# A change to a kernel

A Trainium2 kernel in Tile. Each change is traced through the code before it is run; then its result is given, and at the end why.

## The inputs

From the reference program:

~~~python
D_MODEL = 1024
BATCH = 1
SEQ = 512
DEPTH = 1
CHUNK = 64
CONV_CH = 512
CONV_WIDTH = 31
HG_HEADS = 4
HG_DK = 128
HG_DV = 128
HG_WIDTH = HG_HEADS * HG_DK
SB_HEADS = 8
SB_DH = 64
SB_WIDTH = SB_HEADS * SB_DH
N_BRANCH = 3
D_FF = 4 * D_MODEL
QBLK = 128
EPS = 1e-6
IN_SIZES = (CONV_CH, CONV_CH, HG_WIDTH, HG_WIDTH, HG_HEADS * HG_DV, HG_HEADS * HG_DV,
            SB_WIDTH, SB_WIDTH, SB_WIDTH, N_BRANCH * D_MODEL)
D_IN = int(sum(IN_SIZES))
SPLIT_IDX = [int(v) for v in np.cumsum(IN_SIZES)[:-1]]
_first_inputs = first_inputs
_narrow_inputs = first_inputs
DEPTH_2 = 2
N_HEADS = 8
HEAD_DIM = 128
D_ATTN = N_HEADS * HEAD_DIM
Q_BLOCK = 128
FORGET_BIAS = 2.0
D_RNN = D_MODEL
N_RNN_BLOCKS = 16
RNN_BLOCK = D_RNN // N_RNN_BLOCKS
CONV_WIDTH_2 = 4
LRU_C = 8.0
D_FF_2 = 2816
NORM_EPS = 1e-6
N_IN = 3 * D_ATTN + N_HEADS + 2 * D_RNN + 2 * D_MODEL
_drawn_inputs = setup_inputs
def setup_inputs(seed=0):
    out = dict(first_inputs(seed))
    for name, value in second_inputs(seed + 1).items():
        if name != "x":
            out[name + "_2"] = value
    return out
def setup_inputs(seed=0):
    import zlib
    import numpy as np
    out = dict(_drawn_inputs(seed))
    spreads = {}
    factors = {'gate_b': 4.997,
     'conv_ln_b': 3.172,
     'sb_qn_g': 4.384,
     'sb_kn_g': 3.059,
     'ffn1_norm_2': 4.953,
     'mix_norm_2': 4.656,
     'q_norm_2': 8.0,
     'k_norm_2': 8.0,
     'conv_b_2': 2.959,
     'lru_b_a_2': 8.0,
     'lru_b_x_2': 8.0,
     'ffn2_norm_2': 5.709}
    for name, (base, spread) in spreads.items():
        noise = np.random.default_rng([zlib.crc32(name.encode()), seed]).standard_normal(out[name].shape)
        drawn = base * np.exp(spread * noise) if base else spread * noise
        out[name] = __import__('jax').numpy.asarray(drawn.astype(out[name].dtype))
    for name, factor in factors.items():
        out[name] = (out[name] * factor).astype(out[name].dtype)
    return out
~~~

## The kernel

This version passes the check below. Parts that the changes do not touch are left out, as marked.

~~~python
from contextlib import ExitStack, nullcontext
import numpy as np
import concourse.bass as bass
import concourse.tile as tile
from concourse import mybir
F32 = mybir.dt.float32
F32R = mybir.dt.float32r
U8 = mybir.dt.uint8
AF = mybir.ActivationFunctionType
OP = mybir.AluOpType
AX = mybir.AxisListType
PSUM = bass.MemoryType.PSUM
DRAM = bass.MemoryType.DRAM
D, S, F1, F2 = 1024, 512, 4096, 2816
CW1, CW2 = 31, 4
EPS = 1e-6
NL = 2
MIX = 3080
MW = 1026
def _cols(name, l, kt, c0):
    return [(name, l, k, 2, c0, 256) for k in range(0, kt, 2)]
def _rows(name, l, kt, c0):
    return [(name, l, k, 1, c0, 512) for k in range(kt)]
# ... lines 24 to 47 left out
def _both(a, b):
    return [c for ab in zip(a, b) for c in ab]
BRANCHES = ((1, "w_hgrn_proj"), (0, "w_conv_proj"), (2, "w_sb_proj"))
def _plan_ffn(n, l):
    p = []
    for f in range(0, 22, 2):
        g = _cols(f"ffn{n}_w_gate_2", l, 8, f * 128)
        u = _cols(f"ffn{n}_w_up_2", l, 8, f * 128)
        p += _both(g, u)
    for m in range(0, 8, 2):
        p += _cols(f"ffn{n}_w_down_2", l, 22, m * 128)
    return p
# ... lines 60 to 89 left out
LAY, NVEC = _vec_layout()
RC, RS, RM = 3.0, 0.6, 0.4
class Build:
    def __init__(self, ctx, tc, ap):
        self.ctx, self.tc, self.nc, self.ap = ctx, tc, tc.nc, ap
        self.n = 0
        self.bg = {}
        self.tags = {}
        self.pool(ctx, "keep", x=8, h=16, y=1, p=1, sq=2, rb=2)
        self.ring = ctx.enter_context(tc.tile_pool(name="ring", bufs=4))
        self.cp = ctx.enter_context(tc.tile_pool(name="cp", bufs=1))
        self.sm = ctx.enter_context(tc.tile_pool(name="sm", bufs=1))
        self.pa = ctx.enter_context(tc.tile_pool(name="pa", bufs=4, space=PSUM))
        self.dp = ctx.enter_context(tc.tile_pool(name="dp", bufs=2, space=DRAM))
        self.tap = lambda *a: None
    def id(self, p):
        self.n += 1
        return f"{p}{self.n}"
    def pool(self, ctx, name, **tags):
        p = ctx.enter_context(self.tc.tile_pool(name=name, bufs=1))
        for tag, bufs in tags.items():
            self.tags[tag] = (p, bufs)
        return p
    def t(self, tag, dt=F32, shape=(128, 512)):
        p, bufs = self.tags[tag]
        return self.lined(p, shape, dt, tag=tag, bufs=bufs, name=self.id(tag))
    def lined(self, p, shape, dt=F32, **how):
        w, to = shape[-1], 64 if how.get("bufs", 1) % 2 else 32
        if len(shape) > 2 or w % to == 0:
            return p.tile(list(shape), dt, **how)
        return p.tile([shape[0], -(-w // to) * to], dt, **how)[:, :w]
    def small(self, w, g="m", bufs=4):
        return self.lined(self.sm, (128, w), tag=f"{g}{w}", bufs=bufs, name=self.id("m"))
    def acc(self):
        return self.pa.tile([128, 512], F32, tag="a", name=self.id("a"))
    def banks(self, ctx, **tags):
        self.px = ctx.enter_context(self.tc.tile_pool(name=self.id("px"), bufs=1, space=PSUM))
        self.pxt = tags
    def aux(self, tag="xm"):
        tag = tag if tag in self.pxt else "xh"
        return self.px.tile([128, 512], F32, tag=tag, bufs=self.pxt[tag], name=self.id(tag))
    def col(self, name, i=0, n=1):
        o, c = LAY[name]
        assert i + n <= c
        return self.cv[:, o + i:o + i + n]
    def hp(self):
        return self.tc.high_priority()
    def stream(self, name, plan):
        self.wap, self.plan, self.pos, self.off = self.ap[name], plan, 0, 0
    def w(self, *key, ordered=False):
        nc = self.nc
        ent = self.plan[self.pos]
        assert ent == key, (ent, key)
        self.pos += 1
        kt, nco = ent[3], ent[5]
        n = kt * nco
        with self.hp():
            raw = self.ring.tile([128, kt, nco], F32, tag="raw", name=self.id("raw"))
            src = self.wap[self.off:self.off + 128 * n].rearrange("(p k n) -> p k n", p=128, k=kt)
            load = nc.sync.dma_start(raw, src)
            if ordered:
                self.pin(load)
            hi = self.ring.tile([128, kt, nco], F32R, tag="hi", name=self.id("hi"))
            lo = self.ring.tile([128, kt, nco], F32R, tag="lo", name=self.id("lo"))
            nc.scalar.copy(hi, raw)
            nc.vector.tensor_tensor(lo, raw, hi.bitcast(F32), op=OP.subtract)
        self.off += 128 * n
        self.behind()
        return hi, lo
    def later(self, stream, pieces, rate):
        self.bg.setdefault(stream, [0.0, rate, []])
        self.bg[stream][1] = rate
        self.bg[stream][2] += pieces
    def behind(self, everything=False):
        for st in self.bg.values():
            st[0] = st[0] + st[1] if st[2] else 0.0
            while st[2] and (everything or st[0] >= 1.0):
                st[0] -= 1.0
                st[2].pop(0)()
    def pin(self, ins):
        self.tc.keep_in_program_order(ins)
        return ins
    def split(self, src, tag):
        hi, lo = self.t(tag, F32R), self.t(tag, F32R)
        self.nc.scalar.copy(hi, src)
        self.nc.vector.tensor_tensor(lo, src, hi.bitcast(F32), op=OP.subtract)
        return hi, lo
    def mm3(self, acc, w, x, start, stop):
        mm = self.nc.tensor.matmul
        mm(acc, w[0], x[0], start=start, stop=False)
        mm(acc, w[0], x[1], start=False, stop=False)
        mm(acc, w[1], x[0], start=False, stop=stop)
    def cols(self, accs, chunk, first, last, x):
        hi, lo = self.w(*chunk)
        k0, kt = chunk[2], chunk[3]
        for m, a in enumerate(accs):
            c = slice(m * 128, m * 128 + 128)
            for kk in range(kt):
                k = k0 + kk
                self.mm3(a, (hi[:, kk, c], lo[:, kk, c]), x[k - first], k == first, k == last)
    def pair(self, name, l, kt, c0, x):
        accs = [self.acc(), self.acc()]
        for ch in _cols(name, l, kt, c0):
            self.cols(accs, ch, 0, kt - 1, x)
        return accs
    def pairs(self, c0, c1, x):
        accs = [self.acc() for _ in range(4)]
        for a, b in zip(c0, c1):
            self.cols(accs[0:2], a, 0, len(c0) * 2 - 1, x)
            self.cols(accs[2:4], b, 0, len(c0) * 2 - 1, x)
        return accs
    def tokens(self, name, l, c0, h):
        accs = [self.acc() for _ in range(4)]
        for ch in _rows(name, l, 8, c0):
            hi, lo = self.w(*ch)
            for tt, a in enumerate(accs):
                ts = slice(tt * 128, tt * 128 + 128)
                k = ch[2]
                x = h[k]
                self.mm3(a, (x[0][:, ts], x[1][:, ts]), (hi[:, 0], lo[:, 0]), k == 0, k == 7)
        return accs
    def rows_of(self, p, scale, xt="xm"):
        ps = self.aux(xt)
        for i in range(4):
            self.nc.tensor.matmul(ps[:, i:i + 1], p[:, i * 128:i * 128 + 128], self.ones[scale][:, 0:1],
                                  start=True, stop=True)
        return ps[:, 0:4]
    def rows_of_sum(self, parts, scale, xt):
        ps = self.aux(xt)
        for n, p in enumerate(parts):
            for i in range(4):
                self.nc.tensor.matmul(ps[:, i:i + 1], p[:, i * 128:i * 128 + 128], self.ones[scale][:, 0:1],
                                      start=n == i == 0, stop=n == len(parts) - 1, skip_group_check=True)
        return ps[:, 0:4]
    def rsqrt(self, src, w, g="m"):
        nc = self.nc
        m, r = self.small(w, g), self.small(w, g)
        nc.vector.tensor_scalar(m, src, EPS, None, op0=OP.add)
        nc.gpsimd.tensor_tensor(r, m, self.mhalf[:, :w], op=OP.pow)
        return r
    def spread(self, rt, xt="xm", tr="rb", out=True):
        nc = self.nc
        ps = self.aux(xt)
        for i in range(4):
            nc.tensor.transpose(ps[:, i * 128:i * 128 + 128], rt[:, i:i + 1].to_broadcast([128, 128]), self.ident)
        if not out:
            return ps
        rb = self.t(tr)
        nc.scalar.copy(rb, ps)
        return rb
    def stats(self):
        rt = self.rsqrt(self.rows_of(self.p, 1.0 / D), 4)
        return rt, self.spread(rt)
    def square(self, x, tag="sq"):
        t = self.t(tag)
        self.nc.scalar.activation(t, x, AF.Square)
        return t
    def add_square(self, x, first):
        if first:
            self.p = self.square(x, "p")
        else:
            q = self.square(x)
            self.nc.vector.tensor_tensor(self.p, self.p, q, op=OP.add)
    def setup(self):
# ... lines 254 to 261 left out
        for v, nm in ((1.0, "one"), (1.0 / D, "oned"), (1.0 / 512, "onec"), (1.0 / 128, "onev")):
            o = self.lined(cp, (128, 128 if v in (1.0, 1.0 / 512) else 2), name=nm)
            nc.gpsimd.memset(o, v)
            self.ones[v] = o
# ... lines 266 to 268 left out
    def mod_dot(self, raw, i, out):
        return self.nc.vector.scalar_tensor_tensor(raw[:, i], raw[:, i], 0.5, self.cs, op0=OP.mult, op1=OP.mult,
                                                   accum_out=out)
    def mod_first(self, j):
        nc = self.nc
        sh, sc = self.mod[:, j:j + 1], self.mod[:, 8 + j:9 + j]
        with self.hp():
            raw = self.t("mq", shape=(128, 2, 1088))[:, :, 0:MW]
            self.pin(nc.sync.dma_start(raw, self.ap["mod_a"][j]))
            for i, o in ((1, sc), (0, sh)):
                self.pin(self.mod_dot(raw, i, o))
            nc.vector.tensor_tensor(sc, sc, self.col("norm1_g", j), op=OP.mult)
    def mod_rest(self, j, tag="mr"):
        nc = self.nc
        raw = self.t(tag, shape=(128, 1, 1088))[:, :, 0:MW]
        nc.sync.dma_start(raw, self.ap["mod_b_"][j])
        g, o = j // 4, 16 + j // 4 * 4
# ... lines 286 to 293 left out
    def warm(self, n):
        one = self.ones[1.0]
        ps = self.aux("xh")
        for _ in range(n):
            self.pin(self.nc.tensor.matmul(ps, one, one[:, None, :].to_broadcast([128, 4, 128]), start=True, stop=True))
    def heads_T(self, *a):
        with self.hp():
            return self.heads_T_(*a)
    def heads_T_(self, src, nh, dh, gain, banks=("xm", "xm")):
        nc = self.nc
        ms, m, r = [self.small(4 * nh) for _ in range(3)]
        for tt in range(4):
            sq = self.square(src[tt], "t")
            nc.vector.tensor_reduce(ms[:, tt * nh:tt * nh + nh], sq.rearrange("p (h d) -> p h d", d=dh),
                                    op=OP.add, axis=AX.X)
        nc.vector.tensor_scalar(m, ms, 1.0 / dh, EPS, op0=OP.mult, op1=OP.add)
        nc.gpsimd.tensor_tensor(r, m, self.mhalf[:, :4 * nh], op=OP.pow)
        for tt in range(4):
            y = src[tt].rearrange("p (h d) -> p h d", d=dh)
            rr = r[:, tt * nh:tt * nh + nh][:, :, None].to_broadcast([128, nh, dh])
            nc.vector.tensor_tensor(y, y, rr, op=OP.mult)
        out = []
        for j in range(4):
            ps = self.aux(banks[j % 2] if "xm" in self.pxt else "xs")
            for tt in range(4):
                nc.tensor.transpose(ps[:, tt * 128:tt * 128 + 128], src[tt][:, j * 128:j * 128 + 128], self.ident)
            o = self.t("qkT")
            nc.scalar.activation(o, ps, AF.Copy, scale=gain)
            out.append(o)
        return out
    def hgrn_levels(self, heads):
        nc = self.nc
        mm = nc.tensor.matmul
        grp = lambda a: a.rearrange("p (g t) -> p g t", g=4)
        st, res = [], []
        for q, k in heads:
            f = self.t("F")
            nc.scalar.activation(f, k, AF.Copy, scale=-1.0, bias=1.0)
            st.append((f, 0))
        tts = [self.t("F") for _ in heads]
        for n, (q, k) in enumerate(heads):
            ST = self.t("ST")
            ps = self.aux("xh")
            for i in range(4):
                s = slice(i * 128, i * 128 + 128)
                mm(ps[:, s], k[:, s], q[:, s], start=True, stop=True)
            nc.vector.tensor_tensor(grp(ST), grp(ps), self.ident[:, None, :].to_broadcast([128, 4, 128]), op=OP.mult)
            nc.vector.tensor_tensor(q, q, st[n][0], op=OP.mult)
            res.append([ST])
        for lv in range(9):
            h = 1 << lv
            nb = 256 // h
            for n, (q, k) in enumerate(heads):
                ps = self.aux("xh")
                if h <= 64:
                    for i in range(4):
                        s = slice(i * 128, i * 128 + 128)
                        mm(ps[:, i * 64:i * 64 + 64], k[:, s],
                           q[:, s].rearrange("p (n c h) -> p n c h", c=2, h=h)[:, :, 1], start=True, stop=True)
                    half = lambda a: a.rearrange("p g (n c h) -> p g n c h", c=2, h=h)[:, :, :, 1]
                    mask = half(self.lvl[:, lv:lv + 1, :]).to_broadcast([128, 4, 64 // h, h])
                    nc.vector.copy_predicated(half(grp(res[n][0])), mask,
                                              ps[:, 0:256].rearrange("p (g n h) -> p g n h", g=4, h=h))
                else:
                    so = self.t("F")
                    if h == 128:
                        mm(ps[:, 0:128], k[:, 0:128], q[:, 128:256], start=True, stop=True)
                        mm(ps[:, 128:256], k[:, 256:384], q[:, 384:512], start=True, stop=True)
                        nc.scalar.copy(so[:, :256], ps[:, :256])
                    else:
                        mm(ps[:, 0:256], k[:, 0:128], q[:, 256:512], start=True, stop=True)
                        mm(ps[:, 256:512], k[:, 128:256], q[:, 256:512], start=True, stop=True)
                        nc.scalar.copy(so, ps)
                    res[n].append(so)
                if h < 256:
                    tot, pos = st[n]
# ... lines 370 to 377 left out
        return res
    def hgrn_out(self, v, hd, ST, so1, so2):
        nc = self.nc
        mm = nc.tensor.matmul
        nv = [v[j][:, hd * 128:hd * 128 + 128] for j in range(4)]
        o = self.aux("xh")
        seq = [(0, 0, 128, ST[:, 0:128]), (0, 128, 256, so1[:, 0:128]), (0, 256, 512, so2[:, 0:256]),
# ... lines 385 to 387 left out
        for n, (j, t0, t1, r) in enumerate(seq):
            mm(o[:, t0:t1], nv[j], r, start=n == 0, stop=n == len(seq) - 1, skip_group_check=True)
        os = self.t("x")
        nc.scalar.activation(os, o, AF.Copy, scale=0.5)
# ... lines 392 to 394 left out
    def sb_part(self, qT, kT, v, hd, ii, out):
        nc = self.nc
        mm = nc.tensor.matmul
        pr = slice((hd % 2) * 64, (hd % 2) * 64 + 64)
        q, k = qT[hd // 2], kT[hd // 2]
        blk = lambda j: slice(j * 128, j * 128 + 128)
        ns = [i * 128 + 128 for i in ii]
        at = [0] + ns[:-1]
        w = sum(ns)
        z = self.aux("xs")
        for i, o, n in zip(ii, at, ns):
            mm(z[:, o:o + n], q[pr, blk(i)], k[pr, :n], start=True, stop=True)
        th, f = self.t("qe"), self.t("fk")
        nc.scalar.activation(th[:, :w], z[:, :w], AF.Tanh, scale=0.5)
# ... lines 409 to 412 left out
        P = self.t("P", shape=(128, 514))
# ... lines 414 to 430 left out
    def conv(self, up, ys, j, tap):
        nc = self.nc
        wv = self.col("conv_w", j * CW1 + tap)
        src = up[j][:, tap:tap + 512]
        if tap == 0:
            nc.scalar.activation(ys[j], src, AF.Identity, scale=wv, bias=self.col("conv_b", j))
        else:
            self.pin(nc.vector.scalar_tensor_tensor(ys[j], src, wv, ys[j], op0=OP.mult, op1=OP.add))
# ... lines 439 to 459 left out
    def silu2(self, a, tag):
        nc = self.nc
        y = self.t(tag)
        with self.hp():
            nc.scalar.activation(y, a, AF.Tanh, scale=0.5)
            nc.vector.scalar_tensor_tensor(y, y, 1.0, a, op0=OP.add, op1=OP.mult)
        return y
    def load_x(self, src):
        self.x = [self.t("x") for _ in range(8)]
        for i in range(8):
            self.nc.gpsimd.dma_start(self.x[i], src(i))
    def first_block(self):
        nc = self.nc
        src = lambda i: self.ap["xT"][i * 128:i * 128 + 128, :]
        with ExitStack() as ctx:
            fp = ctx.enter_context(self.tc.tile_pool(name="fp", bufs=1))
# ... lines 476 to 525 left out
    def first_mix(self, ctx, fp, src):
# ... lines 527 to 530 left out
        with ExitStack() as c0:
            self.pool(c0, "st1", mq=4)
            xn = [self.t("x") for _ in range(8)]
            with self.hp():
# ... lines 535 to 543 left out
                ps = self.rows_of(p, 1.0 / D)
                cr = self.t("mq", shape=(128, 2, 1088))[:, 0, 0:1024]
                cs = self.cs[:, 0:1024]
                nc.gpsimd.memset(self.cs[:, 1024:MW], 2.0)
# ... lines 548 to 555 left out
            for j in range(8):
# ... lines 557 to 559 left out
                with self.hp():
                    nc.vector.scalar_tensor_tensor(xn[j], xn[j], A, rb, op0=OP.mult, op1=OP.mult)
                    hi, lo = self.t("h", F32R), self.t("h", F32R)
                    nc.scalar.activation(hi, xn[j], AF.Identity, bias=sh)
                    nc.vector.scalar_tensor_tensor(lo, xn[j], sh, hi.bitcast(F32), op0=OP.add, op1=OP.subtract)
                h.append((hi, lo))
                for c0_, n in ((0, 4), (4, 2)):
                    hi, lo = self.w("w_in", 0, j, 1, 1280 + c0_ * 128, n * 128, ordered=True)
                    for m in range(n):
                        c = slice(m * 128, m * 128 + 128)
                        self.mm3(accs[(c0_ + m + 4) % 6], (hi[:, 0, c], lo[:, 0, c]), h[j], j == 0, j == 7)
        lb = self.col("hgrn_lb", 0, 4)
        e, mx, sm = self.small(4), self.small(4), self.small(4)
# ... lines 573 to 584 left out
        self.lvl = fp.tile([128, 8, 128], U8, name="lvl")
        for i in range(2):
            raw = self.t("qkT")
            self.pin(nc.gpsimd.dma_start(raw[:, :384 + 128 * i], self.ap["lvl"][:, i * 384:i * 512 + 384]))
            lv = self.lvl[:, 3 * i:3 + 4 * i, :].rearrange("p a b -> p (a b)")
# ... lines 590 to 593 left out
        ys = {}
        with ExitStack() as c2:
            self.pool(c2, "pa1", kf=4, qs=4, vh=4, F=4, ST=2)
            qs = [None, None, self.silu2(accs[4], "qs"), self.silu2(accs[5], "qs")]
            kf = []
            for i in range(4):
# ... lines 600 to 602 left out
                nc.vector.tensor_scalar(kk, kk, c1[:, 4 + i:5 + i], c1[:, i:i + 1], op0=OP.mult, op1=OP.add)
                kf.append(kk)
            cy = [self.t("x") for _ in range(4)]
            for y in cy:
# ... lines 607 to 611 left out
            for a in self.tokens("w_in", 0, 2048, h):
                v = self.t("vh")
                with self.hp():
                    nc.scalar.copy(v, a)
                vh.append(v)
            on = [None] * 4
            for i in (2, 3):
                on[i] = self.hgrn_out(vh, i, *sc[i])
            sc[0], sc[1] = self.hgrn_levels([(qs[0], kf[0]), (qs[1], kf[1])])
            for i in (0, 1):
                on[i] = self.hgrn_out(vh, i, *sc[i])
        self.pool(ctx, "pb1", Y=16, mr=1)
        up = []
        for c in (0, 256):
            sg = []
            for a in self.pair("w_in", 0, 8, 512 + c, h):
                s = self.t("t")
                with self.hp():
                    nc.scalar.activation(s, a, AF.Tanh, scale=0.5)
                sg.append(s)
            for i, a in enumerate(self.pair("w_in", 0, 8, c, h)):
                u = self.t("up", shape=(128, 512 + CW1 - 1))
                nc.gpsimd.memset(u[:, :CW1 - 1], 0.0)
                with self.hp():
                    nc.vector.scalar_tensor_tensor(u[:, CW1 - 1:], sg[i], 1.0, a, op0=OP.add, op1=OP.mult)
                up.append(u)
            self.later("conv", [lambda j=j, tap=tap: self.conv(up, cy, j, tap) for tap in range(CW1)
                                for j in range(len(up) - 2, len(up))], RC)
        self.later("conv", [lambda: self.conv_norm(cy)], RC)
        for n, c in enumerate((3072, 3584, 4096)):
            ts = []
            for a in self.tokens("w_in", 0, c, h):
                v = self.t(("qe", "fk", "v")[n])
                with self.hp():
                    nc.scalar.copy(v, a)
                ts.append(v)
            if n == 0:
                sc8 = self.lined(fp, (128, 1), name="sc8")
                nc.vector.tensor_scalar(sc8, self.col("sb_qn_g"), 0.125, None, op0=OP.mult)
                qT = self.heads_T(ts, 8, 64, sc8)
            elif n == 1:
                kT = self.heads_T(ts, 8, 64, self.col("sb_kn_g"))
            else:
                v = ts
        so = [self.t("sbo") for _ in range(4)]
        self.later("sb", [lambda hd=hd, ii=ii: self.sb_part(qT, kT, v, hd, ii, so[hd // 2])
                          for hd in range(8) for ii in ((0, 1), (2,), (3,))], RS)
        self.later("mod", [lambda j=j: self.mod_rest(j) for j in range(24)], RM)
        ys = {1: []}
        for c in (2560, 2816):
            for a in self.pair("w_in", 0, 8, c, h):
                g = self.silu2(a, "t")
                with self.hp():
                    nc.vector.tensor_tensor(g, g, on[len(ys[1])], op=OP.mult)
                    ys[1].append(self.split(g, "Y"))
        mg = [None] * 8
        for n, (b, wn) in enumerate(BRANCHES):
            if n == 2:
                self.behind(True)
            if n:
                with self.hp():
                    ys[b] = [self.split(s, "Y") for s in (cy if b == 0 else so)]
            for m in range(0, 8, 2):
                ga = self.pair("w_in", 0, 8, 4608 + b * 1024 + m * 128, h)
                ya = self.pair(wn, 0, 4, m * 128, ys[b])
                for i in range(2):
                    if n:
                        y = self.t("t")
                    elif m < 4:
                        y = self.t("x")
                    else:
                        y = self.t("up", shape=(128, 512 + CW1 - 1))[:, :512]
                    with self.hp():
                        bi = b * 8 + m + i
                        nc.scalar.activation(y, ga[i], AF.Tanh, scale=0.5, bias=self.col("gate_b", bi))
                        nc.vector.scalar_tensor_tensor(y, y, 1.0, ya[i], op0=OP.add, op1=OP.mult)
                        if n:
                            g = mg[m + i]
                            nc.vector.tensor_tensor(g, g, y, op=OP.add)
                        else:
                            mg[m + i] = y
        for nm, b in (("yc", 0), ("yh", 1), ("ys", 2)):
# ... lines 694 to 696 left out
    def ready(self, i, norm, spill=None):
        if i == 0:
            self.hx = []
        x = self.x[i]
        self.add_square(x, i == 0)
        y = self.t("y")
        self.nc.vector.tensor_scalar(y, x, self.col(norm, i), None, op0=OP.mult)
        self.hx.append(self.split(y, "h"))
        if spill is not None:
            self.nc.gpsimd.dma_start(spill[i * 128:i * 128 + 128, :], x)
    def ffn(self, n, l, nxt, spill=None):
        nc = self.nc
        h = self.hx
        with ExitStack() as ctx:
            self.pool(ctx, f"ffn{n}{l}", act=44, G=4)
            with self.hp():
                _, rb = self.stats()
            acts = []
            for f in range(0, 22, 2):
                accs = self.pairs(*[_cols(f"ffn{n}_w_{v}_2", l, 8, f * 128) for v in ("gate", "up")], h)
                ga, ua = accs[0:2], accs[2:4]
                for i in range(2):
                    with self.hp():
                        G, U = self.t("G"), self.t("G")
                        nc.vector.tensor_tensor(G, ga[i], rb, op=OP.mult)
                        nc.scalar.activation(G, G, AF.Silu)
                        nc.vector.tensor_tensor(U, ua[i], rb, op=OP.mult)
                        nc.vector.tensor_tensor(U, U, G, op=OP.mult)
                        acts.append(self.split(U, "act"))
            for m in range(0, 8, 2):
                for i, a in enumerate(self.pair(f"ffn{n}_w_down_2", l, 22, m * 128, acts)):
                    with self.hp():
                        x = self.x[m + i]
                        nc.vector.scalar_tensor_tensor(x, a, 0.5, x, op0=OP.mult, op1=OP.add)
                        if nxt:
                            self.ready(m + i, nxt, spill)
                        else:
                            nc.sync.dma_start(self.ap["oT"][(m + i) * 128:(m + i) * 128 + 128, :], x)
    def attn_scores(self, qT, kT, i, hd, ct, cb):
        nc = self.nc
        n = (i + 1) * 128
        ts = slice(i * 128, n)
        ps = self.aux("xs")
        nc.tensor.matmul(ps[:, :n], qT[:, ts], kT[:, :n], start=True, stop=True)
        st = self.t("s")
        s = st[:, :n]
        nc.vector.scalar_tensor_tensor(s, ps[:, :n], ct[:, i * 8 + hd:i * 8 + hd + 1], cb[:, :n],
                                       op0=OP.add, op1=OP.subtract)
        nc.gpsimd.affine_select(st[:, ts], st[:, ts], pattern=[[-1, 128]], compare_op=OP.is_ge,
                                fill=-1e30, base=0, channel_multiplier=1)
        nm, sm, ri = self.small(1, "a", 6), self.small(1, "a", 6), self.small(1, "a", 6)
        nc.vector.tensor_reduce(nm, s, op=OP.max, axis=AX.X, negate=True)
        nc.scalar.activation(s, s, AF.Exp, bias=nm, accum_out=sm)
        nc.vector.reciprocal(ri, sm)
        nc.vector.tensor_scalar(s, s, ri, None, op0=OP.mult)
        return st
    def attn_values(self, st, v, vc, i, o):
        nc = self.nc
        n = (i + 1) * 128
        pt = self.aux("xs")
        for j in range(i + 1):
            js = slice(j * 128, j * 128 + 128)
            nc.tensor.transpose(pt[:, js], st[:, js], self.ident)
        pT = self.t("pT")
        nc.scalar.copy(pT[:, :n], pt[:, :n])
        for j in range(i + 1):
            nc.tensor.matmul(o[:, i * 128:n], v[j][:, vc:vc + 128], pT[:, j * 128:j * 128 + 128],
                             start=(i == 0 and j == 0), stop=(i == 3 and j == 3), skip_group_check=True)
    def attn(self, qT, kT, v, hd0, ct, cdram):
        nc = self.nc
        out, todo = [], []
        def values(st, hd, i):
            if i == 0:
                out.append(self.aux("xh"))
            self.attn_values(st, v, (hd - hd0) * 128, i, out[-1])
            if i == 3:
                y = self.t("x")
                nc.scalar.copy(y, out[-1])
                out[-1] = y
        for hd in range(hd0, hd0 + 4):
            cb = self.t("cb")
            nc.gpsimd.dma_start(cb, cdram[hd:hd + 1, :].to_broadcast([128, 512]))
            for i in range(4):
                todo.append((self.attn_scores(qT[hd - hd0], kT[hd - hd0], i, hd, ct, cb), hd, i))
                if len(todo) > 1:
                    values(*todo.pop(0))
        values(*todo.pop(0))
        return out
    def rnn(self, xr, bd, l, hb, sp4):
        nc = self.nc
        hs = []
        for j0 in range(0, 8, 4):
            av, vv, ix = [], [], []
            for j in range(j0, j0 + 4):
                xc = self.t("xc")
                for tap in range(CW2):
                    wv = self.col(("conv_w_2", l), j * CW2 + tap)
                    src = xr[j][:, tap:tap + 512]
                    if tap == 0:
                        nc.vector.tensor_scalar(xc, src, wv, self.col(("conv_b_2", l), j), op0=OP.mult, op1=OP.add)
                    else:
                        nc.vector.scalar_tensor_tensor(xc, src, wv, xc, op0=OP.mult, op1=OP.add)
                ga, gx = self.aux("xs"), self.aux("xs")
                nc.tensor.matmul(ga, bd[0][j // 4][:, j % 4], xc, start=True, stop=True)
                nc.tensor.matmul(gx, bd[1][j // 4][:, j % 4], xc, start=True, stop=True)
                ti, th, a = self.t("abc"), self.t("abc"), self.t("hm")
                nc.scalar.activation(th, ga, AF.Tanh, scale=0.5, bias=hb[:, j:j + 1])
                nc.scalar.activation(ti, gx, AF.Tanh, scale=0.5, bias=hb[:, 8 + j:9 + j])
                nc.scalar.activation(a, th, AF.Exp, scale=sp4[:, 8 + j:9 + j], bias=sp4[:, 8 + j:9 + j])
                nc.scalar.activation(th, th, AF.Tanh, scale=sp4[:, j:j + 1], bias=sp4[:, j:j + 1])
                a2 = self.square(a, "xc")
                nc.vector.scalar_tensor_tensor(th, a2, 1.0, th, op0=OP.add, op1=OP.mult)
                nc.vector.scalar_tensor_tensor(ti, ti, 1.0, xc, op0=OP.add, op1=OP.mult)
                av.append(a)
                vv.append(th)
                ix.append(ti)
            for v in vv:
                self.pin(nc.scalar.activation(v, v, AF.Sqrt, scale=0.25))
            for a, v, i in zip(av, vv, ix):
                nc.vector.tensor_tensor(i, i, v, op=OP.mult)
                nc.vector.tensor_tensor_scan(a, a, i, 0.0, op0=OP.mult, op1=OP.add)
            hs += av
        return hs
    def decay_rates(self):
        nc = self.nc
        e = self.lined(self.cp, (128, 8 * NL), name="spe")
        m = self.lined(self.cp, (128, 8 * NL), name="spm")
        for l in range(NL):
            lam = self.col(("lru_lambda_2", l), 0, 8)
            i = nc.scalar.activation(e[:, l * 8:l * 8 + 8], lam, AF.Abs)
            if l == 0:
                self.tc.keep_in_program_order(i)
            nc.vector.tensor_scalar(m[:, l * 8:l * 8 + 8], lam, -1.0, 0.0, op0=OP.mult, op1=OP.max)
        nc.scalar.activation(e, e, AF.Exp, scale=-1.0)
        nc.scalar.activation(e, e, AF.Ln, bias=1.0)
        nc.vector.tensor_tensor(e, e, m, op=OP.add)
        self.sp4 = []
        for l in range(NL):
            t = self.lined(self.cp, (128, 16), name=f"sp{l}")
            for i, v in enumerate((4.0, -4.0)):
                nc.vector.tensor_scalar(t[:, i * 8:i * 8 + 8], e[:, l * 8:l * 8 + 8], v, None, op0=OP.mult)
            self.sp4.append(t)
    def softplus_neg(self, e, z, bias=None):
        nc = self.nc
        if bias is None:
            nc.scalar.activation(e, z, AF.Abs)
        else:
            nc.scalar.activation(e, z, AF.Abs, bias=bias)
        nc.scalar.activation(e, e, AF.Exp, scale=-1.0)
        nc.scalar.activation(e, e, AF.Ln, bias=1.0)
    def mix(self, l):
        nc = self.nc
        h = self.hx
        with ExitStack() as ctx:
            lp = ctx.enter_context(self.tc.tile_pool(name=f"lp{l}", bufs=1))
            self.pool(ctx, f"mb{l}", hm=8, t=3, bq=1, qk=5, v=6, qkT=8, cb=2, s=3, pT=2)
            with self.hp():
                rt, rb = self.stats()
            hb = self.lined(lp, (128, 32), name="hb")
            nc.vector.tensor_scalar(hb[:, 0:8], self.col(("lru_b_a_2", l), 0, 8), 0.5, None, op0=OP.mult)
            nc.vector.tensor_scalar(hb[:, 8:16], self.col(("lru_b_x_2", l), 0, 8), 0.5, None, op0=OP.mult)
            nc.vector.tensor_scalar(hb[:, 16:32], self.col(("b_mix", l), 16, 16), 0.5, None, op0=OP.mult)
            sp4 = self.sp4[l]
            qg = self.lined(lp, (128, 1), name="qg")
            nc.vector.tensor_scalar(qg, self.col(("q_norm_2", l)), 128.0 ** -0.5, None, op0=OP.mult)
            def scaled(a, tag):
                y = self.t(tag)
                with self.hp():
                    nc.vector.tensor_tensor(y, a, rb, op=OP.mult)
                return y
            ct = self.lined(lp, (128, 32), name="ct")
            cdram = self.dp.tile([8, 512], F32, name=f"cd{l}")
            with ExitStack() as c2:
                pool = self.pool(c2, f"rn{l}", bd=4, xc=3, abc=8)
                bd = []
                for nm in ("lru_w_a_2", "lru_w_x_2"):
                    b = [self.t("bd", shape=(128, 4, 128)) for _ in range(2)]
                    for hh in range(2):
                        nc.gpsimd.memset(b[hh], 0.0)
                        src = self.ap[nm][l, hh * 8:hh * 8 + 8].rearrange("(j two) c d -> two c j d", two=2)
                        nc.gpsimd.dma_start(b[hh][0:64, :, 0:64], src[0])
                        nc.gpsimd.dma_start(b[hh][64:128, :, 64:128], src[1])
                    bd.append(b)
                xr = []
                for m in range(0, 8, 2):
                    for a in self.pair("w_in_2", l, 8, MIX + m * 128, h):
                        y = scaled(a, "t")
                        u = self.lined(pool, (128, 512 + CW2 - 1), tag="xr", bufs=3, name=self.id("xr"))
                        nc.gpsimd.memset(u[:, :CW2 - 1], 0.0)
                        with self.hp():
                            nc.scalar.activation(u[:, CW2 - 1:], y, AF.Identity, bias=self.col(("b_mix", l), len(xr)))
                        xr.append(u)
                hs = self.rnn(xr, bd, l, hb, sp4)
                self.tap(f"hs{l}", hs[0])
            fa = self.acc()
            for k0 in (0, 4):
                hi, lo = self.w("w_in_2", l, k0, 4, 3072, 128)
                for k in range(4):
                    self.mm3(fa, (hi[:, k], lo[:, k]), h[k0 + k], k0 + k == 0, k0 + k == 7)
            fz, fe, fc = [self.t("s")[0:8] for _ in range(3)]
            with self.hp():
                nc.vector.tensor_tensor(fz, fa[0:8], rb[0:8], op=OP.mult)
            bf = self.col(("b_f", l))[0:8]
            self.softplus_neg(fe, fz, bf)
            nc.vector.tensor_scalar(fz, fz, bf, 0.0, op0=OP.add, op1=OP.min)
            nc.vector.tensor_tensor(fz, fz, fe, op=OP.subtract)
            nc.vector.memset(fe, 1.0)
            nc.vector.tensor_tensor_scan(fc, fe, fz, 0.0, op0=OP.mult, op1=OP.add)
            nc.gpsimd.dma_start(cdram, fc)
            ps = self.aux()
            for i in range(4):
                nc.tensor.transpose(ps[:, i * 8:i * 8 + 8], fc[:, i * 128:i * 128 + 128], self.ident[0:8, 0:8])
            nc.vector.tensor_copy(ct, ps[:, 0:32])
            self.tap(f"fc{l}", fc)
            ya = []
            for hf in range(2):
                for n in range(3):
                    bq = self.t("bq")
                    c = n * 1024 + hf * 512
                    nc.gpsimd.dma_start(bq, self.ap["brow"][l:l + 1, c:c + 512].to_broadcast([128, 512]))
                    ts = []
                    for tt, a in enumerate(self.tokens("w_in_2", l, c, h)):
                        v = self.t("v" if n == 2 else "qk")
                        with self.hp():
                            nc.vector.scalar_tensor_tensor(v, a, rt[:, tt:tt + 1], bq, op0=OP.mult, op1=OP.add)
                        ts.append(v)
                    if n == 0:
                        two = ("xm", "xm") if hf else ("xm", "xh")
                        qT = self.heads_T(ts, 4, 128, qg, two)
                    elif n == 1:
                        kT = self.heads_T(ts, 4, 128, self.col(("k_norm_2", l)), two)
                ya += self.attn(qT, kT, ts, hf * 4, ct, cdram)
                if hf == 0:
                    self.pool(ctx, f"my{l}", Y=16)
                    yr = []
                for m in range(4 * hf, 4 * hf + 4, 2):
                    for i, a in enumerate(self.pair("w_in_2", l, 8, MIX + 1024 + m * 128, h)):
                        with self.hp():
                            z, w = scaled(a, "t"), self.t("sq")
                            bz = self.col(("b_mix", l), 8 + m + i)
                            nc.vector.tensor_scalar(z, z, bz, None, op0=OP.add)
                            nc.scalar.activation(w, z, AF.Square)
                            nc.vector.tensor_scalar(w, w, 0.044715, 1.0, op0=OP.mult, op1=OP.add)
                            nc.vector.tensor_tensor(w, w, z, op=OP.mult)
                            nc.scalar.activation(w, w, AF.Tanh, scale=0.7978845608028654)
                            nc.vector.scalar_tensor_tensor(z, w, 1.0, z, op0=OP.add, op1=OP.mult)
                            nc.vector.scalar_tensor_tensor(z, z, 0.5, hs[m + i], op0=OP.mult, op1=OP.mult)
                            yr.append(self.split(z, "Y"))
            self.tap(f"yr{l}", yr[0][0].bitcast(F32))
            mg = [None] * 8
            for n, (o, wn) in enumerate(((3072, "w_o_rnn_2"), (2048, "w_o_attn_2"))):
                if n:
                    self.tap(f"ya{l}", ya[0])
                    with self.hp():
                        yh = [self.split(y, "Y") for y in ya]
                for m in range(0, 8, 2):
                    ga = self.pair("w_in_2", l, 8, MIX + o + m * 128, h)
                    yo = self.pair(wn, l, 8, m * 128, yh if n else yr)
                    for i in range(2):
                        with self.hp():
                            s = scaled(ga[i], "t" if n else "hm")
                            bi = 16 + 8 * (1 - n) + m + i
                            nc.scalar.activation(s, s, AF.Tanh, scale=0.5, bias=hb[:, bi:bi + 1])
                            nc.vector.scalar_tensor_tensor(s, s, 1.0, yo[i], op0=OP.add, op1=OP.mult)
                            if n:
                                g = mg[m + i]
                                nc.vector.tensor_tensor(g, g, s, op=OP.add)
                            else:
                                mg[m + i] = s
            with self.hp():
                mh = [self.split(y, "Y") for y in mg]
            self.load_x(lambda i: self.spill[i * 128:i * 128 + 128, :])
            x = self.x
# ... lines 970 to 974 left out
    def run(self, stop=99):
        self.setup()
        self.first_block()
        self.banks(self.ctx, xm=1, xh=1, xs=2)
        for i in range(8):
            self.tap(f"x1_{i}", self.x[i])
        for l in range(NL):
# ... lines 982 to 984 left out
            self.spill = self.dp.tile([D, S], F32, name=f"xs{l}")
# ... lines 986 to 989 left out
            for i in range(8):
                self.tap(f"xm{l}_{i}", self.x[i])
            self.ffn(2, l, ("ffn1_norm_2", l + 1) if l + 1 < NL else None)
def _pack(plan, arrs):
    out = []
    for name, l, k0, kt, c0, n in plan:
        b = arrs[name][l][k0 * 128:(k0 + kt) * 128, c0:c0 + n]
        out.append(b.reshape(kt, 128, n).transpose(1, 0, 2).reshape(-1))
    return np.concatenate(out)
def _layout(inp):
# ... lines 1000 to 1014 left out
    def put(key, m):
        o, c = LAY[key]
        vec[:m.shape[0], o:o + c] = m
    def cut(v):
        return v.reshape(-1, 128).T
# ... lines 1020 to 1045 left out
def kernel(**inputs):
# ... lines 1047 to 1050 left out
    for name, v in _layout(inputs).items():
        arrays[f"in_{name}"] = v
        ap[name] = nc.dram_tensor(f"in_{name}", v.shape, mybir.dt.from_np(v.dtype), kind="ExternalInput").ap()
    ap["oT"] = nc.dram_tensor("out_0_dram", (D, S), F32, kind="ExternalOutput").ap()
    with tile.TileContext(nc, schedule_with_timeline_sim=True) as tc, ExitStack() as ctx:
        Build(ctx, tc, ap).run()
    r = run_bass_kernel_spmd(nc, [arrays], core_ids=[0])
    return np.ascontiguousarray(r.results[0]["out_0_dram"].T).reshape(1, S, D)
~~~

## The check

Each version is built for the chip and then run in the instruction-level simulator with its race detector on. The run must end, and the outputs must be finite and agree with the reference within bounds. A version can fail by a data race, a semaphore race, a deadlock, NaN or inf, wrong values, a read of memory that it has not written, or a refusal by the build. The simulator fills memory that was never written with NaN and refuses most reads of bytes that still belong to an earlier tile. Tile gives a tile its slot at its first write; tiles of one tag take their slots in the order in which the code first writes them, while other ready work may be reordered; a deadlock over slots is found when the kernel is built.

## Change 1, to the kernel above

~~~diff
--- before.py
+++ after.py
@@ -169,8 +169,8 @@
     def pin(self, ins):
         self.tc.keep_in_program_order(ins)
         return ins
-    def split(self, src, tag):
-        hi, lo = self.t(tag, F32R), self.t(tag, F32R)
+    def split(self, src, tag, shape=(128, 512)):
+        hi, lo = self.t(tag, F32R, shape), self.t(tag, F32R, shape)
         self.nc.scalar.copy(hi, src)
         self.nc.vector.tensor_tensor(lo, src, hi.bitcast(F32), op=OP.subtract)
         return hi, lo
@@ -774,7 +774,7 @@
                 nc.scalar.copy(y, out[-1])
                 out[-1] = y
         for hd in range(hd0, hd0 + 4):
-            cb = self.t("cb")
+            cb = self.t("cb" if hd % 2 else "p")
             nc.gpsimd.dma_start(cb, cdram[hd:hd + 1, :].to_broadcast([128, 512]))
             for i in range(4):
                 todo.append((self.attn_scores(qT[hd - hd0], kT[hd - hd0], i, hd, ct, cb), hd, i))
@@ -797,8 +797,9 @@
                     else:
                         nc.vector.scalar_tensor_tensor(xc, src, wv, xc, op0=OP.mult, op1=OP.add)
                 ga, gx = self.aux("xs"), self.aux("xs")
-                nc.tensor.matmul(ga, bd[0][j // 4][:, j % 4], xc, start=True, stop=True)
-                nc.tensor.matmul(gx, bd[1][j // 4][:, j % 4], xc, start=True, stop=True)
+                xd = self.split(xc, "x")
+                for g, b in ((ga, bd[0][j // 4]), (gx, bd[1][j // 4])):
+                    self.mm3(g, [v[:, j % 4] for v in b], xd, True, True)
                 ti, th, a = self.t("abc"), self.t("abc"), self.t("hm")
                 nc.scalar.activation(th, ga, AF.Tanh, scale=0.5, bias=hb[:, j:j + 1])
                 nc.scalar.activation(ti, gx, AF.Tanh, scale=0.5, bias=hb[:, 8 + j:9 + j])
@@ -849,7 +850,7 @@
         h = self.hx
         with ExitStack() as ctx:
             lp = ctx.enter_context(self.tc.tile_pool(name=f"lp{l}", bufs=1))
-            self.pool(ctx, f"mb{l}", hm=8, t=3, bq=1, qk=5, v=6, qkT=8, cb=2, s=3, pT=2)
+            self.pool(ctx, f"mb{l}", hm=8, t=3, qk=5, v=6, qkT=8, cb=1, s=3, pT=2)
             with self.hp():
                 rt, rb = self.stats()
             hb = self.lined(lp, (128, 32), name="hb")
@@ -867,16 +868,16 @@
             ct = self.lined(lp, (128, 32), name="ct")
             cdram = self.dp.tile([8, 512], F32, name=f"cd{l}")
             with ExitStack() as c2:
-                pool = self.pool(c2, f"rn{l}", bd=4, xc=3, abc=8)
+                pool = self.pool(c2, f"rn{l}", bd=8, xc=3, abc=6)
                 bd = []
                 for nm in ("lru_w_a_2", "lru_w_x_2"):
-                    b = [self.t("bd", shape=(128, 4, 128)) for _ in range(2)]
+                    b = [self.t("abc", shape=(128, 4, 128)) for _ in range(2)]
                     for hh in range(2):
                         nc.gpsimd.memset(b[hh], 0.0)
                         src = self.ap[nm][l, hh * 8:hh * 8 + 8].rearrange("(j two) c d -> two c j d", two=2)
                         nc.gpsimd.dma_start(b[hh][0:64, :, 0:64], src[0])
                         nc.gpsimd.dma_start(b[hh][64:128, :, 64:128], src[1])
-                    bd.append(b)
+                    bd.append([self.split(v, "bd", (128, 4, 128)) for v in b])
                 xr = []
                 for m in range(0, 8, 2):
                     for a in self.pair("w_in_2", l, 8, MIX + m * 128, h):
@@ -911,7 +912,7 @@
             ya = []
             for hf in range(2):
                 for n in range(3):
-                    bq = self.t("bq")
+                    bq = self.t("y")
                     c = n * 1024 + hf * 512
                     nc.gpsimd.dma_start(bq, self.ap["brow"][l:l + 1, c:c + 512].to_broadcast([128, 512]))
                     ts = []
~~~

### Trace

1. Hunks in order.
 - `split` gains `shape`, passed to both `self.t` calls.
 - `attn`: `cb` uses tag `p` for even heads and `cb` for odd ones.
 - `rnn`: `xc` is split into two `x` tiles. Two fp32 matmuls become two `mm3` groups into `ga` and `gx` (two `xs` banks).
 - `mix` pool: `bq` goes, `cb` 2→1.
 - `rn` pool: `bd` 4→8, `abc` 8→6. Raw gate blocks move to `abc`, and their splits take `bd`.
 - `bq` uses tag `y`.

2. `split` with a 3-D shape. `lined` sends `len(shape) > 2` straight to `p.tile`, so `bd` tiles are [128,4,128], 2048 bytes a partition, as before. The copy writes `hi` and the subtract writes `lo`, both from the fp32 `abc` tile. The other calls keep the default (128,512). Every byte of `hi` and `lo` is written before a matmul reads it.

3. Are the raw blocks fully written before the split? `nc.gpsimd.memset(b[hh], 0.0)` covers the whole tile, then two DMAs fill the diagonal quarters. Tile tracks those writes against the split's reads. Four raw tiles fit in six `abc` slots, and their last readers are the splits, which come before `rnn`. Eight `bd` tiles in eight slots, so the count fits.

4. The matmuls. `bd[0][j // 4]` is now a `(hi, lo)` pair. For j=5, `j // 4` = 1 and `j % 4` = 1, so `[v[:, 1] for v in b]` gives two [128,128] F32R operands. `mm3(g, w, xd, True, True)` issues start=True, then False, then False with stop=True, 512 fp32 columns in one bank. The Trainium skill's rule that the first matmul of a group clears the bits and the rest accumulate is kept. `ga` and `gx` are separate tiles, so neither group clears the other.

5. `x` slots: eight. Each j takes two, read only by its six matmuls. The earlier residual tiles are spilled before `mix` (`self.spill`; the call is partly left out), and `load_x` reloads them late. Four trips fill eight slots, and trip 5 reuses trip 1's after its matmuls. `ya` takes its tiles from the same tag after `rnn`. No holder here waits on a later `x` tile.

6. `p` with one slot: `self.p` is read by `stats()` at the head of `mix`, through `rows_of`. Head 0's `cb` then takes the slot, head 1 the `cb` slot, and head 2 waits for head 0's four score instructions. Those do not need head 2's buffer. `add_square` takes `p` again only in a later `ready`. The slot turns over.

7. `y` with one slot: its earlier holders are the products in `ready`, each read by a split. `bq` for a given n is read by four `scalar_tensor_tensor` lines and is then free. Only the DMA's overlap shrinks, since `bufs` was already 1 under the old tag.

8. Space: `bd` adds 4 × 2 KiB; `abc` gives back 4 KiB, `cb` 2 KiB and `bq` 2 KiB. While `rn` is open the net is zero, and afterwards the `mb` pool alone is smaller. No growth.

9. `abc` with six slots, traced through `rnn` at j0=0. Each trip does `ti, th, a = self.t("abc"), self.t("abc"), self.t("hm")`. First writes:
 - j=0: `th0`, `ti0` take two slots (the raw blocks having left).
 - j=1: `th1`, `ti1`, four held.
 - j=2: `th2`, `ti2`, six held.
 - j=3: `th3` is written by `nc.scalar.activation(th, ga, AF.Tanh, ...)` and needs a seventh.

10. What frees an earlier one? `vv.append(th)` and `ix.append(ti)` keep all of them for the loops after the j loop. `th0` is next touched by `self.pin(nc.scalar.activation(v, v, AF.Sqrt, scale=0.25))` and then by `tensor_tensor(i, i, v, op=OP.mult)`. `ti0` is last read by the scan. So no `abc` slot returns until at least the first Sqrt has run. With the old eight slots, 4 × 2 fitted exactly.

11. Could the scheduler run Sqrt 0, its product and its scan ahead of j=3's Tanh? Their data needs only j=0, so a free scheduler could, and `ti0` and `th0` would come back. The pin stands against this: `pin` calls `self.tc.keep_in_program_order(ins)`. The Sqrt lines stand in the code after every ScalarE instruction of the j loop, including the Tanh on `ga` for j=3.

12. Does the pin order the Sqrt against unpinned neighbours, or only against other pinned instructions? Its implementation is not printed. The uses speak for the first: `decay_rates` pins a single `AF.Abs`, for l == 0 only, and the four Sqrts are pinned behind a loop of Tanh, Exp and Square, which serves to keep the table sets apart. The Trainium skill puts a table-set switch at about 2.7 µs on ScalarE and advises doing all of one set before the next. Holding the Sqrts only in order among themselves would not achieve that grouping.

13. Under that reading: `th3` waits for a slot, the slot waits for Sqrt 0, and Sqrt 0 must follow `th3`'s Tanh on the same engine. The cycle is closed by code order alone and is met in the first j0 group of layer 0. `ga` and `gx` of j=3 hold both `xs` banks meanwhile, so PE has no way round it. A deadlock over slots is found when the kernel is built.

14. Weighing. The splits, accumulation groups, borrowed tags and space sum hold up. The fault is eight simultaneously live `abc` tiles in six slots, with the pinned Sqrts as the only release. It should appear as a slot deadlock at build, ahead of any numerical effect. The remaining doubt is whether the pin binds only pinned instructions, in which case the Sqrt chain of j=0 could slip ahead and the version would probably pass. The forecast is a deadlock.

Verdict before the run: it deadlocks (chance of passing: 22 in 100).

### Result

The version deadlocked.

~~~text
DeadlockException: Deadlock detected!
Tile p2597_12025 (needed by I-12026, InstDMACopy from kernel.py::778) is waiting for a slot of tag 'p' of pool 'keep' (bufs=1); all of that tag's slots are held by p2538_11852.
Tile cb2628_12118 (needed by I-12119, InstDMACopy from kernel.py::778) is waiting for a slot of tag 'cb' of pool 'mb0' (bufs=1); all of that tag's slots are held by cb2566_11932.
Tile xr2325_10973 (needed by I-10974, InstMemset from kernel.py::886) is waiting for a slot of tag 'xr' of pool 'rn0' (bufs=3); all of that tag's slots are held by xr2305_10884, xr2307_10889, xr2323_10968.
Tile abc2359_11078 (needed by I-11080, InstActivation from kernel.py::804) is waiting for a slot of tag 'abc' of pool 'rn0' (bufs=6); all of that tag's slots are held by abc2331_10993, abc2332_10994, abc2340_11021, abc2341_11022, abc2349_11049, abc2350_11050.
Tile y2754_12638 (needed by I-12639, InstDMACopy from kernel.py::917) is waiting for a slot of tag 'y' of pool 'keep' (bufs=1); all of that tag's slots are held by y2706_12431.
Tile t2698_12403 (needed by I-12404, InstTensorTensor from kernel.py::866) is waiting for a slot of tag 't' of pool 'mb0' (bufs=3); all of that tag's slots are held by t2324_10971, t2676_12301, t2680_12315.
Tile hi2724_12511 (needed by I-12513, InstTensorCopy from kernel.py::154) is waiting for a slot of tag 'hi' of pool 'ring' (bufs=4); all of that tag's slots are held by hi2712_12439, hi2715_12457, hi2718_12475, hi2721_12493.
Tile a2709_12435 (needed by I-12449, InstMatmult from kernel.py::179) is waiting for a slot of tag 'a' of pool 'pa' (bufs=4); all of that tag's slots are held by a2684_12329, a2685_12330, a2707_12433, a2708_12434.
Tile raw2759_12644 (needed by I-12645, InstDMACopy from kernel.py::149) is waiting for a slot of tag 'raw' of pool 'ring' (bufs=4); all of that tag's slots are held by raw2723_12509, raw2726_12527, raw2729_12545, raw2732_12563.
[cut]
~~~

## Trying a fix

Step 9 found it: `abc2359_11078`, fourth trip's `th` (line 804), needs a seventh slot beside the six holders, `abc2331_10993` to `abc2350_11050`; `abc=6` set it off. The listing is cut. A repair must house eight live tiles; `v`, idle during `rnn`, takes `ti` without added space.

~~~diff
--- before.py
+++ after.py
@@ -801,5 +801,5 @@
                 for g, b in ((ga, bd[0][j // 4]), (gx, bd[1][j // 4])):
                     self.mm3(g, [v[:, j % 4] for v in b], xd, True, True)
-                ti, th, a = self.t("abc"), self.t("abc"), self.t("hm")
+                ti, th, a = self.t("v"), self.t("abc"), self.t("hm")
                 nc.scalar.activation(th, ga, AF.Tanh, scale=0.5, bias=hb[:, j:j + 1])
                 nc.scalar.activation(ti, gx, AF.Tanh, scale=0.5, bias=hb[:, 8 + j:9 + j])
~~~

One group now holds four `abc` and four `v` tiles, six slots each. The second group fills both tags at j=5; j=6 waits only for the first group's Sqrt, product and scan, which stand earlier. Pools keep their sizes. The new risk is that attention's `v` tiles wait for `rnn`, yet nothing printed in `rnn` waits for them. A fault hidden in the borrowed `x`, `p` or `y` tags remains possible. Chance of passing: 84 in 100.

The patched version passed the check.

The run confirms that `v` relieves `abc`; the patched version was not run on a chip. The patch cures the fault and keeps the whole change. It gives up some freedom of order: attention's `v` tiles now follow `rnn`'s. "`v`, idle during `rnn`" holds in code order only. "A repair must house eight live tiles" is false: releasing some earlier would do too. The borrowed `x`, `p` and `y` tags were not tested alone.

## Why change 1 failed

A tag needs as many slots as a loop keeps tiles alive before their first release, if the releasing instruction is held, by a pin or otherwise, behind the loop's later writes. `vv.append(th)` and `ix.append(ti)` keep both tiles of every trip for the loops after. The passing kernel was protected by `abc=8`, exactly 4 × 2. That the pin kept the Sqrts behind the unpinned Tanh is likely; the code of `keep_in_program_order` is not printed.

On a chip. The build stops while the instructions are being ordered, so no program exists and nothing reaches a chip.

The trace in hindsight. Steps 9 to 11 decided it. Step 12 rested on a guess about the pin, whose code is not printed; the result supports it. Step 5 relied on a partly left-out call, and its "read only by its six matmuls" is false: the subtract in `split` also reads `hi`.

In step 13, "so PE has no way round it" does not follow from the `xs` banks: the message lists a matmult waiting on tag `a`, so PE work beyond `rnn` was ready up to that point, and the cycle needs no `xs` bank. Step 10's "no `abc` slot returns until at least the first Sqrt has run" holds. The `p`, `y` and `cb` entries do not show the changed use of those tags at fault: the patched version keeps it.

To carry over. When a change cuts a tag's `bufs`, count the tiles a loop keeps alive, in lists or otherwise, before anything releases them, and check whether the releasing instruction is held, by a pin or otherwise, behind the loop's later writes.
